# A change to a kernel

A Trainium2 kernel in raw Bass. Each change is traced through the code before it is run; then its result is given, and at the end why.

## The inputs

From the reference program:

~~~python
D_MODEL = 1024
BATCH = 1
SEQ = 512
DEPTH = 1
MLSTM_HEADS = 4
MLSTM_HEAD_DIM = D_MODEL // 8
MLSTM_WIDTH = MLSTM_HEADS * MLSTM_HEAD_DIM
HGRN_HEADS = 4
HGRN_HEAD_DIM = D_MODEL // 8
HGRN_WIDTH = HGRN_HEADS * HGRN_HEAD_DIM
MIX_WIDTH = MLSTM_WIDTH + HGRN_WIDTH
CONV_WIDTH = 4
MLSTM_CHUNK = 64
HGRN_CHUNK = 16
D_FF = ((8 * D_MODEL // 3 + 255) // 256) * 256
FFN_RESIDUAL_WEIGHT = 0.5
EPS = 1e-6
N_MOD = 9
M_NEG = -1e30
PROJ_SPLITS = [MLSTM_WIDTH, MLSTM_WIDTH, MLSTM_WIDTH, MLSTM_WIDTH, 2 * MLSTM_HEADS,
               HGRN_WIDTH, HGRN_WIDTH, HGRN_WIDTH, HGRN_WIDTH]
PROJ_WIDTH = sum(PROJ_SPLITS)
PROJ_IDX = list(np.cumsum(PROJ_SPLITS)[:-1])
DEPTH_2 = 2
GRID_W = 64
N_MIXERS = 2
NA_HEADS = 16
NA_HEAD_DIM = D_MODEL // NA_HEADS
NA_KH = 8
NA_KW = 16
DA_HEADS = 8
DA_HEAD_DIM = D_MODEL // (2 * DA_HEADS)
Q_BLOCK = 128
T5_BUCKETS = 32
T5_MAX_DIST = 128
D_FF_2 = 2816
CONV_WIDTH_2 = 3
PLE_DIM = 256
N_NORMS = 5
N_A_LAYERS = (DEPTH_2 + 1) // 2
def setup_inputs(seed=0):
    out = dict(first_inputs(seed))
    for name, value in second_inputs(seed + 1).items():
        if name != "x":
            out[name + "_2"] = value
    return out
def setup_inputs(seed=0):
    import zlib
    import numpy as np
    out = dict(_drawn_inputs(seed))
    spreads = {}
    factors = {'ffn1_pre_g': 4.535,
     'ffn1_post_g': 5.387,
     'mlstm_conv_b': 37.939,
     'hgrn_norm_g': 13.445,
     'ffn2_pre_g': 4.961,
     'ffn2_post_g': 6.058,
     't5_table_2': 8.0,
     'ffn_conv_b_2': 3.868,
     'mlstm_norm_g': 4.097,
     'da_subln_g_2': 7.377,
     'hgrn_lb_logits': 3.153}
    for name, (base, spread) in spreads.items():
        noise = np.random.default_rng([zlib.crc32(name.encode()), seed]).standard_normal(out[name].shape)
        drawn = base * np.exp(spread * noise) if base else spread * noise
        out[name] = __import__('jax').numpy.asarray(drawn.astype(out[name].dtype))
    for name, factor in factors.items():
        out[name] = (out[name] * factor).astype(out[name].dtype)
    return out
~~~

## The kernel

This version passes the check below. Parts that the changes do not touch are left out, as marked.

~~~python
from contextlib import ExitStack
import numpy as np
import concourse.bass as bass
from concourse import mybir
F32 = mybir.dt.float32
F32R = mybir.dt.float32r
U8 = mybir.dt.uint8
ALU = mybir.AluOpType
ACT = mybir.ActivationFunctionType
P = 128
D = 1024
S = 512
KT = D // P
F = 2816
FT = F // P
UC = 256
UNIT = KT * UC
J = F // UC
TT = S // P
NH = 4
# ... lines 21 to 47 left out
class Steps:
    def __init__(self, eng, sem):
        self.eng, self.sem, self.n = eng, sem, 0
    def step(self, ins):
        ins.then_inc(self.sem, 1)
        self.n += 1
    def wait(self):
        self.eng.wait_ge(self.sem, self.n)
    def do(self, ins):
        self.step(ins)
        self.wait()
def build(nc, A, out):
    ctx = ExitStack()
    with ctx:
        def sb(name, shape, dt=F32, where=ctx):
            return where.enter_context(nc.sbuf_tensor(name, shape, dt))
        def sem(name):
            return ctx.enter_context(nc.semaphore(name))
# ... lines 66 to 68 left out
        with ExitStack() as c:
            yo_ffn = sb("yo_ffn", [P, KT, S], F32, c)
        with ExitStack() as c:
# ... lines 72 to 80 stand in the diff
            t5rows = sb("t5rows", [8, BIAS_ROW], F32, c)
        yl = sb("yl", [P, KT, S], F32R)
        coef = sb("coef", [P, 6, KT])
        lbc = sb("lbc", [P, 4, NH])
# ... lines 85 to 89 left out
        R = sb("rstd", [P, S])
        ms = sb("ms", [P, S])
        with ExitStack() as c:
# ... lines 93 to 98 left out
        ones = sb("ones", [P, P])
# ... lines 100 to 106 left out
        uT = sm[:, 0:TT * NH]
# ... lines 108 to 112 left out
        with ExitStack() as c:
            hidh = sb("hidh", [P, FT, S], F32R, c)
            hidl = sb("hidl", [P, FT, S], F32R, c)
        with ExitStack() as c:
            ada_z = sb("ada_z", [P, 11, UNIT], F32, c)
        with ExitStack() as c:
            mqk = sb("mqk", [P, 2 * NH, S], F32, c)
            mv = sb("mv", [P, TT, S], F32, c)
            mo = sb("mo", [P, NH, S], F32, c)
# ... lines 122 to 126 left out
            att = sb("att", [P, 4, S], F32, c)
# ... lines 128 to 160 left out
        X = [ctx.enter_context(nc.psum_tensor(f"X{i}", [P, S], F32)) for i in range(4)]
# ... lines 162 to 164 left out
        done = sem("done")
# ... lines 166 to 212 left out
        tap_ready = sem("tap_ready")
        fg_ready = sem("fg_ready")
# ... lines 215 to 220 stand in the diff
        mb_mm = sem("mb_mm")
        warg = sem("warg")
# ... lines 223 to 226 left out
        nd_mm = sem("nd_mm")
        mt_mm = sem("mt_mm")
# ... lines 229 to 240 left out
        o_ready = sem("o_ready")
# ... lines 242 to 263 left out
        da_p = sem("da_p")
        da_t = sem("da_t")
# ... lines 266 to 279 stand in the diff
        act_sem = sem("act_steps")
        out_sem = sem("out_sem")
        W = {n: A[n][0] for n in ("ffn1_w_gate", "ffn1_w_up", "ffn1_w_down", "w_in", "w_out", "ffn2_w_gate",
                                  "ffn2_w_up", "ffn2_w_down", "na_w_qkv_2", "na_w_o_2", "da_w_qkv_2", "da_w_o_2")}
        def cols(w, c0, n=UC):
            return w[:, bass.ds(c0, n)].rearrange("(k p) n -> p k n", p=P)
        PS = G + X
        units = []
        UB = {}
        BB = {}
        TB = {}
        BANK = []
# ... lines 292 to 301 left out
        GU = 4 * J
# ... lines 303 to 308 left out
        for layer in range(2):
# ... lines 310 to 335 left out
        for z, (kind, x) in enumerate(HEADS):
# ... lines 337 to 433 left out
        def qk_place(x):
            i, r = divmod(x, 6)
            tile, lower = (aq, oh) if r < 2 else (ak, ol)
            n = 2 * i + r % 2
            return tile[:, n, :], qkh[:, 4 * (r // 2) + 2 * (i % 2) + r % 2, :], lower[:, n, :]
        def da_v(x):
            return x % 4 * P
        def f32(ap):
            return ap.bitcast(F32)
        def flat(ap):
# ... lines 444 to 450 stand in the diff
        def head_bank(x):
            return X[0] if x < 2 * NH else G[3]
        def head_root(x):
            return R[:, :] if x < 2 * NH else B2[:, 0, 0:S]
        WIN = ((0, 192, 0), (64, 256, 192), (192, 256, 192), (320, 192, 448))
# ... lines 456 to 469 left out
            return ap.rearrange("p (c r) -> p c r", r=8)
        rows_dram = nc.dram_tensor("t5_rows", (8, BIAS_ROW), F32, kind="Internal").ap()
# ... lines 472 to 477 stand in the diff
        def _(sp):
            ada = A["ada_w"][0].rearrange("(k p) n -> p k n", p=P)
            def load_ahead(i):
                sp.dma_start(ada_place(i).rearrange("p (k n) -> p k n", n=UC), ada[:, :, i * UC:(i + 1) * UC])\
                    .then_inc(ada_in[i], 16)
            def load(n):
                if n >= 2:
                    sp.wait_ge(lo, 2 * (n - 2) + 2)
                if units[n] == ("mix", GATE_UNIT):
                    full = raw[:, n % 2, :].rearrange("p (k n) -> p k n", n=UC)
# ... lines 488 to 498 stand in the diff
                    sp.dma_start(proj_dram[layer, :, t, :], pp(layer, t)).then_inc(proj_out, 16)
            for i in (0, 4):
# ... lines 501 to 510 left out
            sp.wait_ge(row_mm, 2)
            load_ahead(10)
            sp.wait_ge(msum_ready, ADA_FIRST)
            load_ahead(12)
            sp.wait_ge(row_mm, 3)
            load_ahead(14)
# ... lines 517 to 532 stand in the diff
                    store_proj(1)
                for layer in range(2):
                    if n == UB[f"gate{layer}"] + 1:
                        sp.wait_ge(done, BB[f"ffn{2 + layer}"] + GU + 20)
                        sp.wait_ge(proj_out, 16 * KT * (layer + 1))
                        sp.dma_start(pproj[:, :, :], proj_dram[layer]).then_inc(pproj_in, 16)
                load(n)
            for k in range(KT):
                sp.wait_ge(h_ready, H_END - KT + k + 1)
                sp.dma_start(out.rearrange("(k p) t -> p k t", p=P)[:, k, :], h[:, k, :]).then_inc(out_sem, 16)
            sp.wait_ge(out_sem, 16 * KT)
        @block.gpsimd
        def _(pool):
            nc.gpsimd.memset(ones[:, :], 1.0).then_inc(memset_done, 1)
# ... lines 547 to 559 left out
            def na_bands():
                pool.wait_ge(rpb_skew_out, 128)
                pool.wait_ge(done, BB["qkv0"])
                for p in range(8):
                    if p >= 2:
                        pool.wait_ge(nbias_ready, p - 1)
                    for m in range(2):
                        src = bass.AP(skew_dram.tensor, skew_dram.offset + (2 * p + m) * 16 * 8 * 480 + 7 * 32,
                                      [[8 * 480, 16], [480 - 32, 8], [1, UC]])
                        pool.dma_start(nhank[:, p % 2, m, :], src).then_inc(nhank_in[p % 2], 16)
                    if p % 2:
                        na_v(p // 2)
            def da_bands():
                pool.wait_ge(rows_skew_out, 16)
                pool.wait_ge(done, BB["qkv1"])
                for x in range(8):
                    if x >= 2:
                        pool.wait_ge(da_m, 8 * (x - 1))
# ... lines 578 to 595 stand in the diff
            for i in range(16, 36):
                if i > 16:
                    pool.wait_ge(msum_ready, ADA_SEQ.index(i - 1) + 1)
                pool.dma_start(ada_c.rearrange("p (k n) -> p k n", n=UC), ada[:, :, i * UC:(i + 1) * UC])\
                    .then_inc(ada_c_in, 16)
            pool.wait_ge(ada_done, len(ADA_SEQ))
            band = A["rpb_band"]
            for q in range(16):
# ... lines 604 to 609 stand in the diff
                    for i in range(8):
                        pool.dma_start(skew_dram[:, i, :], rpb_dram.rearrange("h q r c -> (h q) (r c)"))\
                            .then_inc(rpb_skew_out, 16)
# ... lines 613 to 628 stand in the diff
                    da_bands()
        @block.scalar
        def _(act):
            st = Steps(act, act_sem)
            act.dma_start(vec[:, 0:NVEC], A["vecs"]).then_inc(vec_in, 16)
            act.dma_start(small[:, 0:8], A["small"]).then_inc(vec_in, 16)
            for k in range(KT):
                act.dma_start(h[:, k, :], A["xT"][k * P:(k + 1) * P, :]).then_inc(x_in[k], 16)
            act.dma_start(cst[:, :], A["consts"]).then_inc(consts_in, 16)
            act.wait_ge(vec_in, 32)
            nc.scalar.activation(silc[:, 0:KT], vec[:, VOFF["c"]:VOFF["c"] + KT], ACT.Silu).then_inc(setup_act, 1)
            def setup_loads():
                act.wait_ge(done, BB["ffn0"] + GU)
                act.dma_start(levels[:, :, :], A["levels"].rearrange("p (a s) -> p a s", a=2)).then_inc(setup_in, 16)
                act.dma_start(onehot[:, :], A["onehot"]).then_inc(setup_in, 16)
                act.dma_start(t5[:, 0:8], A["t5_table_2"]).then_inc(setup_in, 16)
            def setup():
# ... lines 646 to 653 left out
                for i in range(2):
                    st.step(nc.scalar.activation(t5rows[:, i * S:(i + 1) * S], X[2 + i][0:8, :], ACT.Copy, scale=-1.0))
                st.wait()
                act.dma_start(rows_dram, t5rows[:, :]).then_inc(rows_out, 16)
            def split_hi(hh):
                if hh >= NB:
                    return
                n = hh // 2
                act.wait_ge(loaded[n % 2], 16 * (n // 2 + 1))
                if units[n] == ("mix", GATE_UNIT):
                    act.wait_ge(fcols_in, 16)
                if hh >= 4:
# ... lines 666 to 682 stand in the diff
                nc.scalar.activation(pp(layer, t), PS[BANK[g]][:, :], ACT.Copy).then_inc(gfree[BANK[g]], 1)
            def square(e, k, src):
                n = SQ[e] + k
                if n >= 2:
                    act.wait_ge(sq_acc, n - 1)
                nc.scalar.activation(C2[:, n % 2, :], src, ACT.Square, scale=1.0 / 32.0).then_inc(sq_ready, 1)
            def log_and_exp():
                nc.scalar.preload_act_table_set("natural_log_exp_and_others")
            def rsqrt(to, of, bias, scale=1.0):
                if bias is None:
                    st.do(nc.scalar.activation(to, of, ACT.Ln, scale=scale))
                else:
                    st.do(nc.scalar.activation(to, of, ACT.Ln, bias=bias, scale=scale))
                return nc.scalar.activation(to, to, ACT.Exp, scale=-0.5)
            def root(e):
                to, of = root_place(e), X[0][:, :]
                if e == 11:
                    act.wait_ge(stat_mm, 1)
                elif e in SQ:
                    act.wait_ge(sq_acc, SQ[e] + KT)
                else:
                    act.wait_ge(ms_ready, POST[e])
                    of = ms[:, :]
                rsqrt(to, of, lamc[:, 5:6] if e in LATE else lamc[:, 4:5]).then_inc(rstd_ready, 1)
            def pre_bias(e, first=None):
                if e:
                    proj_tile(e // 2 - 1, 0)
                    root(e)
                    proj_tile(e // 2 - 1, 1)
                scale, bias = pre_scale(e)
                for k in range(KT) if first is None else first:
                    n = KT * PRE[e] + k
# ... lines 715 to 719 left out
                    nc.scalar.activation(yh[:, k, :], B2[:, k % 2, 0:S], ACT.Copy).then_inc(yh_ready, 1)
# ... lines 721 to 728 left out
            def out_tile(e, k, b, g, yo):
                act.wait_ge(done, b + 1)
# ... lines 731 to 738 left out
                to = acc_yy if k == 0 else A2[:, 1, :] if k < KT - 1 else acc[:, :]
                nc.scalar.activation(to, yo[:, k, :], ACT.Square, scale=1.0 / 32.0).then_inc(yy_ready, 1)
            def turn(n):
# ... lines 742 to 745 left out
                nc.scalar.activation(x, C2[:, 0, :], ACT.Copy).then_inc(h_turned, 1)
            def ffn(f, e):
                b0, g0, conv, hb = BB[f"ffn{f}"], TB[f"ffn{f}"], f >= 2, FT * f
                for j in range(J):
                    for i in range(2):
                        b, g = b0 + 4 * j + i, g0 + 4 * j + i
                        split_hi(b + 4)
                        act.wait_ge(done, b + 1)
                        if not conv:
                            if j:
                                act.wait_ge(hid_ready, hb + 2 * j + i - 1)
                            to, of = A2[:, i, :], PS[BANK[g]][:, :]
                            if f == 1:
                                to, of = columns_of(to), by_column(of)
                            nc.scalar.activation(to, of, ACT.Silu).then_inc(gfree[BANK[g]], 1)
                    for i in range(2):
# ... lines 762 to 773 left out
                        nc.scalar.activation(hidh[:, 2 * j + i, :], A2[:, i, :], ACT.Copy).then_inc(hidh_ready, 1)
# ... lines 775 to 781 left out
                for s in range(12):
                    for t in range(2):
# ... lines 784 to 799 stand in the diff
                split_hi(b0 + GU + 24 + 3)
            def product(name, e, yo):
                for b in range(8):
# ... lines 803 to 816 stand in the diff
                act.wait_ge(ho_ready, x + 1)
                nc.scalar.activation(C2[:, 0, :], A2[:, x % 2, :], ACT.Square).then_inc(hsq, 1)
# ... lines 819 to 826 left out
            def head_hi(x, to):
                act.wait_ge(ho2_ready, x + 1)
                nc.scalar.activation(to, A2[:, x % 2, :], ACT.Copy).then_inc(o_hi, 1)
            def mix():
                b0 = BB["mix"]
                def token_rows(dst, half, t, g):
                    to = dst[:, 2 * t:2 * t + 2, half * UC:(half + 1) * UC]
# ... lines 834 to 844 left out
                def block(b, kind, half, t, g):
                    if kind in "qk":
                        act.wait_ge(done, b + 1)
# ... lines 848 to 855 left out
                    act.wait_ge(done, b + 1)
# ... lines 857 to 862 left out
                    if kind == "if":
                        act.wait_ge(proj_out, 16 * KT)
                        nc.scalar.activation(mo[0:4, 0, :], bank[0:4, :], ACT.Copy)
                        nc.scalar.activation(mo[0:4, 1, :], bank[32:36, :], ACT.Copy).then_inc(gfree[BANK[g]], 1)
                    else:
                        if kind == "hg":
                            act.wait_ge(sc_mm, 2 * TT)
                        to = {"hf": hk, "hq": hq}[kind][:, c, :] if kind != "hg" else silu_hg(c)
                        nc.scalar.activation(to, bank[:, :], ACT.Copy).then_inc(gfree[BANK[g]], 1)
# ... lines 872 to 900 left out
                def finish(z, kind, x, f):
                    o = A2[:, z % 2, :]
                    if kind == "M" and f == 0:
                        act.wait_ge(nd_mm, z + 1)
# ... lines 905 to 939 left out
                for b in range(6):
# ... lines 941 to 944 left out
                    else:
                        split_hi(b0 + b + 4)
                        act.wait_ge(done, b0 + b + 1)
                        to, fn = (hk, ACT.Sigmoid) if kind == "hf" else (hq, ACT.Silu)
                        nc.scalar.activation(to[:, b % 2, :], PS[BANK[g]][:, :], fn).then_inc(gfree[BANK[g]], 1)
# ... lines 950 to 953 left out
                for s, (z, kind, x, i) in enumerate(SLOTS):
# ... lines 955 to 966 left out
                    if s == 16:
                        t = mo[0:4, 2, :]
                        act.wait_ge(row_x, 1)
# ... lines 970 to 976 stand in the diff
                    if s == 26:
                        log_f(2)
                        log_f(3)
                    if s in GATE_SLOT:
                        k = O_ORDER.index(GATE_SLOT[s])
                        kind, x = GATE_SLOT[s]
                        act.wait_ge(gated, k + 1)
                        nc.scalar.activation(moh[:, o_tile(kind, x), :], (mo if kind == "M" else hg)[:, x, :],
                                             ACT.Copy).then_inc(o_hi, 1)
            def qkv_block(layer, x):
                b, g = BB[f"qkv{layer}"] + x, TB[f"qkv{layer}"] + x
                if x % 6 < 4:
                    split_hi(b + 4)
                    if layer and x >= 6:
                        qk_upper(x)
                else:
                    act.wait_ge(done, b + 1)
# ... lines 994 to 998 left out
                    for a in range(2):
                        j = 2 * (x % 2) + a
                        to = dv[:, j, da_v(2 * (x // 6)):da_v(2 * (x // 6)) + UC] if layer else staged[:, j, :]
# ... lines 1002 to 1007 left out
            def qk_upper(x):
# ... lines 1009 to 1011 left out
                tile, upper, _ = qk_place(x)
                nc.scalar.activation(upper, tile, ACT.Copy).then_inc(qk_hi, 1)
# ... lines 1014 to 1022 left out
            def na_turned(s):
# ... lines 1024 to 1027 left out
                for m in range(2):
                    nc.scalar.activation(nPT[:, p % 2, m, u, :], X[2 + m][:, :], ACT.Copy).then_inc(na_c, 1)
            def na_hi(p):
                act.wait_ge(na_o, p + 1)
                nc.scalar.activation(oh[:, p, :], G[2][:, :], ACT.Copy).then_inc(o_hi, 1)
# ... lines 1033 to 1090 left out
            def turn_back(e, t):
# ... lines 1092 to 1095 left out
                nc.scalar.activation(by_column(B2[:, t % 2, 0:S]), columns_of(h[:, t, :]), ACT.Copy).then_inc(h_back, 1)
            def gate(layer, e):
                b0 = BB[f"gate{layer}"]
                for t in range(KT):
                    if t == 0:
                        split_hi(b0 + 4)
                        split_hi(b0 + 5)
                        root(e)
# ... lines 1104 to 1111 stand in the diff
                        y_of_h(e + 1, t - 1, H_BASE[e], yh)
                        if t + 1 < KT:
# ... lines 1114 to 1117 left out
            def turn_row(n):
# ... lines 1119 to 1121 left out
                nc.scalar.activation(ada_row[0:1, :], X[2][0:1, 0:UC], ACT.Copy)
                nc.scalar.activation(ada_row[64:65, :], X[2][64:65, 0:UC], ACT.Copy).then_inc(row_copied, 1)
# ... lines 1124 to 1162 left out
        def _(dve):
# ... lines 1164 to 1168 left out
            def setup_one():
                st.do(nc.vector.tensor_tensor(lbc[:, 0, :], lbv[:, 0:4], lbv[:, 4:8], ALU.max))
                st.step(nc.vector.tensor_tensor(lbv[:, 0:4], lbv[:, 0:4], lbc[:, 0, :], ALU.subtract))
                nc.vector.tensor_tensor(lbv[:, 4:8], lbv[:, 4:8], lbc[:, 0, :], ALU.subtract).then_inc(setup_dve, 1)
# ... lines 1173 to 1221 left out
            def split_lo(hh):
                if hh >= NB:
                    return
                dve.wait_ge(hi, hh + 1)
                src, place = half_parts(hh)
                nc.vector.tensor_tensor(place(wl), src, f32(place(wh)), ALU.subtract).then_inc(lo, 1)
# ... lines 1228 to 1254 left out
            def low_of_h(e, k, hi_part, dst):
                dve.wait_ge(yh_ready, KT * PRE[e] + k + 1)
                to, of, upper = dst[:, k, :], h[:, k, :], f32(hi_part[:, k, :])
# ... lines 1258 to 1264 left out
            def sum_tile(e, k, g, yo):
# ... lines 1266 to 1271 left out
                to = acc_hy if k == 0 else A2[:, 0, :] if k < KT - 1 else C2[:, 0, :]
# ... lines 1273 to 1307 left out
            def post(e, yo, hh=None, behind=None):
                root(e)
                upper, lower = (gh, gl) if e + 1 in (10, 15) else (yh, yl)
# ... lines 1311 to 1325 left out
            def ffn(f, e):
                b0, g0, conv, hb = BB[f"ffn{f}"], TB[f"ffn{f}"], f >= 2, FT * f
                seq = ADA_FIRST
                step = 8 if f == 2 else 1
# ... lines 1330 to 1409 left out
            def cumsum(dst, src, initial=0.0):
                p, w = src.shape
                return nc.vector.tensor_tensor_scan(dst, ones[0:p, 0:1].broadcast_to([p, w]), src, initial,
                                                    ALU.mult, ALU.add)
            def mix():
# ... lines 1415 to 1455 left out
                def level_sub(x, i):
                    half = 1 << (i - 1)
                    nb = S // (2 * half)
                    src = B2[:, 0 if i <= 7 else 1, 0:S].rearrange("p (b w) -> p b w", w=2 * half)
# ... lines 1460 to 1474 left out
                def level_copy(x, i):
# ... lines 1476 to 1484 left out
                    elif i <= 7:
                        def upper(ap):
# ... lines 1487 to 1507 left out
                def weight_scores(z, x, j):
# ... lines 1509 to 1511 left out
                    if j == 0:
                        dve.wait_ge(nd_mm, z)
                    nc.vector.scalar_tensor_tensor(att[:, j, P * j:S], X[2 + n % 2][:, 0:w], DH ** -0.5,
                                                   C2[:, n % 2, 0:w], ALU.mult, ALU.mult).then_inc(s_ready, 1)
                def finish(z, kind, x, f):
                    o = A2[:, z % 2, :]
                    if kind == "H":
                        if f == 0:
                            level_copy(x, LEVELS)
                        elif f == 1:
                            dve.wait_ge(nd_mm, z + 1)
# ... lines 1523 to 1527 left out
                    else:
                        if f == 0:
                            dve.wait_ge(nd_mm, z + 1)
                            nc.vector.tensor_copy(o, G[2][:, :]).then_inc(ho_ready, 1)
                            dve.wait_ge(em_ready, x + 1)
                            dve.wait_ge(mt_mm, x + 1)
                            nc.vector.scalar_tensor_tensor(R[:, :], X[1][:, :], EPS, R[:, :], ALU.mult, ALU.max)\
                                .then_inc(dsq_ready, 1)
                        elif f == 3:
                            head_gain(z, vec[:, VOFF["mnorm"] + x:VOFF["mnorm"] + x + 1], mo[:, x, :])
                def rows(s):
                    xi, xf, t1, t2 = mo[0:4, 0, :], mo[0:4, 1, :], hg[0:4, 2, :], hg[0:4, 3, :]
                    if s == 15:
# ... lines 1541 to 1564 stand in the diff
                        dve.wait_ge(mo_gate, x + 1)
                    else:
                        dve.wait_ge(batch, 4)
                    o, gate = (mo, hf[:, x, :]) if kind == "M" else (hg, silu_hg(x))
                    dve.wait_ge(ho2_ready, HEADS.index((kind, x)) + 1)
                    nc.vector.tensor_tensor(o[:, x, :], o[:, x, :], gate, ALU.mult).then_inc(gated, 1)
                def low_o(s):
                    kind, x = GATE_SLOT[s]
                    k, o = o_tile(kind, x), (mo if kind == "M" else hg)[:, x, :]
                    dve.wait_ge(o_hi, O_ORDER.index((kind, x)) + 1)
                    nc.vector.tensor_tensor(mol[:, k, :], o, f32(moh[:, k, :]), ALU.subtract).then_inc(o_ready, 1)
                for b in range(4):
                    split_lo(b0 + b + 4)
# ... lines 1578 to 1584 left out
                for s, (z, kind, x, i) in enumerate(SLOTS):
# ... lines 1586 to 1590 left out
                    if kind == "H":
# ... lines 1592 to 1597 left out
                        if i == 1:
                            if z:
                                dve.wait_ge(nd_mm, z)
# ... lines 1601 to 1654 left out
            def qk_lower(x):
                tile, upper, lower = qk_place(x)
# ... lines 1657 to 1781 left out
            def gate(layer, e):
# ... lines 1783 to 1793 left out
                split_lo(b0 + 4)
                split_lo(b0 + 5)
                root(e)
                for t in range(KT):
                    g = g0 + t
                    dve.wait_ge(done, b0 + t + 1)
                    to, of, by = A2[:, t % 2, :], PS[BANK[g]][:, :], R[:, :]
# ... lines 1801 to 1814 stand in the diff
            root(0)
            rooted(0, 0)
            rooted(0, 1)
            for hh in range(2):
                split_lo(hh)
            for p2 in range(4):
                low(0, 2 * p2)
                low(0, 2 * p2 + 1)
                if p2 == 0:
                    for hh in (2, 3):
                        split_lo(hh)
# ... lines 1826 to 1853 left out
        def _(pe):
# ... lines 1855 to 1910 left out
            def opening(b, g, e, count, xh, xl, before=None):
                rounds = KT if count < 4 else KT - 2
                for k in range(rounds):
# ... lines 1914 to 1924 left out
                    for i in range(count):
                        ins = nc.tensor.matmul(PS[BANK[g + i]][:, :], wh[:, (b + i) % 4, k, :], xl[:, k, :],
                                               start=False, stop=k == KT - 1)
                        if k == KT - 1:
                            ins.then_inc(done, 1)
                if count == 4:
                    pe.wait_ge(y_ready, KT * PRE[e] + KT)
                    for i in range(count):
# ... lines 1933 to 1936 left out
                        ins.then_inc(done, 1)
# ... lines 1938 to 1940 left out
            def token_major_steps(b, g, t, xh, xl):
# ... lines 1942 to 1953 left out
                ins.then_inc(done, 1)
# ... lines 1955 to 1960 left out
            def stat_last(e):
# ... lines 1962 to 1968 left out
                nc.tensor.matmul(X[3][:, :], ones[:, :], acc_yy, start=True, stop=False)
                pe.wait_ge(hy_last, p + 1)
                nc.tensor.matmul(X[2][:, :], ones[:, :], C2[:, 0, :], start=False, stop=True)
                pe.wait_ge(yy_ready, KT * (p + 1))
                nc.tensor.matmul(X[3][:, :], ones[:, :], acc[:, :], start=False, stop=True).then_inc(sums_mm, 1)
            def stat_each(e):
                for k in range(KT):
                    n = SQ[e] + k
                    pe.wait_ge(sq_ready, n + 1)
                    nc.tensor.matmul(X[0][:, :], ones[:, :], C2[:, n % 2, :], start=k == 0, stop=k == KT - 1)\
                        .then_inc(sq_acc, 1)
            def stat_late(e):
                pe.wait_ge(sq_acc, SQ[e] + KT)
# ... lines 1982 to 1989 stand in the diff
                        pe.wait_ge(rstd_ready, 2 * layer + 2)
                    if t == 6:
                        pe.wait_ge(ms_ready, layer + 1)
                    for k in range(2):
                        c = slice(k * D + t * P, k * D + (t + 1) * P)
                        ins = passes(PS[BANK[g0 + t]][:, :], upper[:, c], lower[:, c], ph[:, k, :], pl[:, k, :],
# ... lines 1996 to 2019 left out
            def product(name, e, o_count, xh, xl, first=0):
                pe.wait_ge(o_ready, o_count)
# ... lines 2022 to 2033 left out
            def output_steps(name, o_base, k_of, xh, xl, x_read):
                b, g = BB[name], TB[name]
                for tiles, order in (((0, 1), range(6)), ((2, 3), range(6)), (range(4), (6,)), (range(4), (7,))):
                    for n in order:
                        pe.wait_ge(o_ready, o_base + n + 1)
                        for i in tiles:
# ... lines 2040 to 2047 left out
                            if n == KT - 1:
                                ins.then_inc(done, 1)
# ... lines 2050 to 2065 left out
                yield from output_steps("mixo", 0, lambda n: o_tile(*O_ORDER[n]), moh, mol,
                                        lambda: pe.wait_ge(s_ready, TT * NH))
            def mix():
# ... lines 2069 to 2108 left out
                def level_values(z, x):
# ... lines 2110 to 2126 left out
                    ins.then_inc(nd_mm, 1)
# ... lines 2128 to 2152 left out
                for s, (z, kind, x, i) in enumerate(SLOTS):
# ... lines 2154 to 2157 left out
                    elif kind == "M":
# ... lines 2159 to 2163 left out
                        if i == 0:
                            pe.wait_ge(uT_ready, 1)
                            if x:
                                pe.wait_ge(dsq_ready, x)
                            gate_row(x, mo[0:4, 3, :]).then_inc(mb_mm, 1)
# ... lines 2169 to 2171 left out
                        if i == TT:
                            values(z, x, TT - 1).then_inc(nd_mm, 1)
                            pe.wait_ge(em_row, 1)
                            gate_row(x, mrow[0:4, :]).then_inc(mt_mm, 1)
                    else:
                        more(n)
                    for fz, fkind, fx, f in FIN.get(s, ()):
                        if fkind == "H" and f == 0:
                            level_values(fz, fx)
# ... lines 2181 to 2187 stand in the diff
                        ins.then_inc(uT_mm, 1)
                for _ in side:
                    pass
            def root_column():
                for j in range(TT):
                    ins = nc.tensor.matmul(X[1][:, j:j + 1], R[0:1, j * P:(j + 1) * P], ones[0:1, 0:1],
# ... lines 2194 to 2207 left out
            def beside(layer):
                b0, g0 = BB[f"qkv{layer}"], TB[f"qkv{layer}"]
                for x in range(6, 24):
# ... lines 2211 to 2216 left out
                    for k in range(KT):
                        ins = passes(PS[BANK[g]][:, :], wh[:, b % 4, k, :], wl[:, b % 4, k, :], yh[:, k, :],
                                     yl[:, k, :], k == 0, k == KT - 1)
                        if k == KT - 1:
                            ins.then_inc(done, 1)
# ... lines 2222 to 2231 left out
            def na_scores(s):
# ... lines 2233 to 2241 left out
                for i in range(2):
                    qt = 2 * u + i
                    k0, w, _ = WIN[qt]
# ... lines 2245 to 2259 left out
            def na_values(p):
# ... lines 2261 to 2264 left out
                for part in range(5):
                    for m in range(2):
# ... lines 2267 to 2269 left out
                        v, x, to = ((av[:, 1, c], t[:, 0, 0:2 * P], slice(0, 2 * P)),
# ... lines 2271 to 2457 left out
~~~

## The check

Each version is built for the chip and then run in the instruction-level simulator with its race detector on. The run must end, and the outputs must be finite and agree with the reference within bounds. A version can fail by a data race, a semaphore race, a deadlock, NaN or inf, wrong values, a read of memory that it has not written, or a refusal by the build. The simulator fills memory that was never written with NaN and refuses most reads of bytes that still belong to an earlier tile.

## Change 1, to the kernel above

~~~diff
--- before.py
+++ after.py
@@ -72,9 +72,15 @@
             ada_y = sb("ada_y", [P, 2, UNIT], F32, c)
         with ExitStack() as c:
             yo_att = sb("yo_att", [P, KT, S], F32, c)
+        with ExitStack() as c:
+            sb("under_later", [P, 4, S], F32, c)
+            later_h = sb("later_h", [P, D], F32R, c)
+            later_l = sb("later_l", [P, D], F32R, c)
         yh = sb("yh", [P, KT, S], F32R)
         with ExitStack() as c:
             p32 = sb("p32", [P, 2, S], F32, c)
+            sb("under_later_32", [P, 4, S], F32, c)
+            later_32 = sb("later_32", [P, D], F32, c)
         with ExitStack() as c:
             levels = sb("levels", [P, 2, S], F32, c)
             onehot = sb("onehot", [32, BIAS_ROW], F32, c)
@@ -215,6 +221,7 @@
         ln_ready = sem("ln_ready")
         row_x = sem("row_x")
         row_l = sem("row_l")
+        row_max = sem("row_max")
         row_done = sem("row_done")
         uT_mm = sem("uT_mm")
         uT_ready = sem("uT_ready")
@@ -266,14 +273,16 @@
         da_c = sem("da_c")
         da_o = sem("da_o")
         p_in = sem("p_in")
-        ph_ready = sem("ph_ready")
-        pl_ready = sem("pl_ready")
         pg_ready = sem("pg_ready")
         proj_mm = sem("proj_mm")
         lev_ready = sem("lev_ready")
-        pw_in = sem("pw_in")
         pw_hi = sem("pw_hi")
         pw_lo = sem("pw_lo")
+        later_in = sem("later_in")
+        later_hi = sem("later_hi")
+        later_lo = sem("later_lo")
+        half_out = sem("half_out")
+        halves_in = sem("halves_in")
         proj_out = sem("proj_out")
         pproj_in = sem("pproj_in")
         dve_sem = sem("dve_steps")
@@ -444,7 +453,8 @@
             return ap.rearrange("p a s -> p (a s)")
         PHL = ((hidl[:, 4:6, :], hidl[:, 6:8, :]), (hidh[:, 8:10, :], hidh[:, 10:12, :]))
         PW = ((flat(mqk[:, 4:8, :]), flat(hidh[:, 0:4, :]), flat(hidl[:, 0:4, :])),
-              (flat(att[:, :, :]), flat(hidl[:, 10:14, :]), flat(hidl[:, 18:22, :])))
+              (None, flat(hidl[:, 10:14, :]), flat(hidl[:, 18:22, :])))
+        LATER = ((2, 0), (5, 0), (7, 1))
         HALVES = (slice(0, D), slice(D, 2 * D))
         def pp(layer, t):
             return (mo, hg)[t // 4][:, t % 4, :] if layer == 0 else (hf, hv)[t // 4][:, t % 4, :]
@@ -472,6 +482,7 @@
         rows_skew = nc.dram_tensor("t5_skew", (8, P, BIAS_ROW), F32, kind="Internal").ap()
         skew_dram = nc.dram_tensor("rpb_skew", (16 * 16, 8, 15 * 32), F32, kind="Internal").ap()
         rpb_dram = nc.dram_tensor("rpb_rows", (16, 16, 15, 32), F32, kind="Internal").ap()
+        later_dram = nc.dram_tensor("later_halves", (3, 2, P, D), F32R, kind="Internal").ap()
         proj_dram = nc.dram_tensor("proj_rows", (2, P, KT, S), F32, kind="Internal").ap()
         block = ctx.enter_context(nc.Block())
         @block.sync
@@ -488,11 +499,6 @@
                     sp.dma_start(full[:, :, 32:36], cols(W["w_in"], MIX_COL["if"] + 4, 4)).then_inc(fcols_in, 16)
                 dst, src = unit_dma(n)
                 sp.dma_start(dst, src).then_inc(loaded[n % 2], 16)
-            def load_p(layer):
-                sp.dma_start(p32[:, :, :], A["pT"][layer].rearrange("(k p) t -> p k t", p=P)).then_inc(p_in, 16)
-            def load_pw(layer):
-                sp.dma_start(PW[layer][0].rearrange("p (k n) -> p k n", n=D), cols(A["ple_w_proj_2"][layer], 0, D))\
-                    .then_inc(pw_in, 16)
             def store_proj(layer):
                 for t in range(KT):
                     evicted(sp, TB[f"proj{layer}"] + t)
@@ -517,16 +523,11 @@
             for n in range(4, NU):
                 if n == UB["ffn0"] + 2 * J + 10:
                     sp.wait_ge(lev_ready, 1)
-                    load_p(0)
-                if n == UB["mixo"] + 2:
-                    sp.wait_ge(done, BB["mixo"])
-                    load_p(1)
+                    sp.dma_start(p32[:, :, :], A["pT"][0].rearrange("(k p) t -> p k t", p=P)).then_inc(p_in, 16)
                 if n == UB["mix"] + 1:
                     sp.wait_ge(done, BB["ffn0"] + GU + 20)
-                    load_pw(0)
-                if n == UB["ffn1"]:
-                    sp.wait_ge(nd_mm, 8)
-                    load_pw(1)
+                    sp.dma_start(PW[0][0].rearrange("p (k n) -> p k n", n=D), cols(A["ple_w_proj_2"][0], 0, D))\
+                        .then_inc(p_in, 16)
                 if n == UB["mix"] + 4:
                     store_proj(0)
                 if n == UB["ffn1"] + 4:
@@ -578,18 +579,40 @@
                     src = bass.AP(rows_skew.tensor, rows_skew.offset + x * P * BIAS_ROW + P - 1,
                                   [[BIAS_ROW - 1, P], [1, NAB]])
                     pool.dma_start(dbias[:, x % 2, :], src).then_inc(dbias_in[x % 2], 16)
-            def p_lower(layer):
-                pool.wait_ge(ph_ready, layer + 1)
-                ph, pl = PHL[layer]
+            def lower_halves():
+                pool.wait_ge(pw_hi, 1)
+                ph, pl = PHL[0]
                 nc.gpsimd.tensor_tensor(flat(pl), flat(p32[:, :, :]), f32(flat(ph)), ALU.subtract)\
-                    .then_inc(pl_ready, 1)
-            def pw_lower(layer):
-                if layer:
-                    pool.wait_ge(mt_mm, NH)
-                src, upper, lower = PW[layer]
+                    .then_inc(pw_lo, 1)
+                src, upper, lower = PW[0]
                 for i, c in enumerate(HALVES):
-                    pool.wait_ge(pw_hi, 2 * layer + i + 1)
+                    pool.wait_ge(pw_hi, i + 2)
                     nc.gpsimd.tensor_tensor(lower[:, c], src[:, c], f32(upper[:, c]), ALU.subtract).then_inc(pw_lo, 1)
+            def load_halves():
+                pool.wait_ge(half_out, 96)
+                pool.wait_ge(nd_mm, 2 * NH)
+                for i, to in enumerate(PHL[1]):
+                    pool.dma_start(flat(to), later_dram[2, i]).then_inc(halves_in, 16)
+                pool.wait_ge(mt_mm, NH)
+                pool.wait_ge(o_ready, 2 * NH)
+                for i, to in enumerate(PW[1][1:]):
+                    for k in range(2):
+                        pool.dma_start(to[:, HALVES[k]], later_dram[k, i]).then_inc(halves_in, 16)
+            def later_halves():
+                pool.wait_ge(done, BB["ffn0"] + GU)
+                for r in range(3):
+                    if r < 2:
+                        pool.dma_start(later_32[:, :], A["ple_w_proj_2"][1][r * P:(r + 1) * P, :])\
+                            .then_inc(later_in, 16)
+                    else:
+                        pool.dma_start(later_32.rearrange("p (k t) -> p k t", t=S),
+                                       A["pT"][1].rearrange("(k p) t -> p k t", p=P)).then_inc(later_in, 16)
+                    pool.wait_ge(later_hi, r + 1)
+                    nc.gpsimd.tensor_tensor(later_l[:, :], later_32[:, :], f32(later_h[:, :]), ALU.subtract)\
+                        .then_inc(later_lo, 1)
+                    pool.wait_ge(later_lo, r + 1)
+                    pool.dma_start(later_dram[r, 0], later_h[:, :]).then_inc(half_out, 16)
+                    pool.dma_start(later_dram[r, 1], later_l[:, :]).then_inc(half_out, 16)
             ada = A["ada_w"][0].rearrange("(k p) n -> p k n", p=P)
             pool.wait_ge(sq_acc, KT)
             pool.wait_ge(y_ready, KT)
@@ -604,6 +627,7 @@
                 pool.dma_start(rpb_dram[:, 15 - q, :, :],
                                bass.AP(band.tensor, band.offset + 40 + q, [[BIAS_ROW, 16], [64, 15], [1, 32]]))\
                     .then_inc(rpb_out, 16)
+            later_halves()
             for e, norm in enumerate(NORMS):
                 if e == 2:
                     pool.wait_ge(rpb_out, 256)
@@ -613,16 +637,14 @@
                     pool.wait_ge(rows_out, 16)
                     pool.dma_start(rows_skew, rows_dram.rearrange("h (a s) -> h a s", a=1)
                                    .broadcast_to([8, P, BIAS_ROW])).then_inc(rows_skew_out, 16)
-                    p_lower(0)
-                    pw_lower(0)
+                    lower_halves()
                 if e == 3:
                     for n in range(NH * TT):
                         pool.wait_ge(wexp, n + 1)
                         w = C2[:, n % 2, 0:P]
                         nc.gpsimd.affine_select(out=w, in_=w, compare_op=ALU.is_ge, fill=0.0, base=0,
                                                 pattern=[[1, P]], channel_multiplier=-1).then_inc(wdiag, 1)
-                    p_lower(1)
-                    pw_lower(1)
+                    load_halves()
                 if e == 7:
                     na_bands()
                 if e == 12:
@@ -666,17 +688,19 @@
                     act.wait_ge(done, half_free(hh - 4))
                 src, place = half_parts(hh)
                 nc.scalar.activation(place(wh), src, ACT.Copy).then_inc(hi, 1)
-            def p_upper(layer):
-                act.wait_ge(p_in, 16 * (layer + 1))
-                if layer:
-                    act.wait_ge(nd_mm, 2 * NH)
-                else:
-                    act.wait_ge(done, BB["ffn0"] + GU + 20)
-                nc.scalar.activation(flat(PHL[layer][0]), flat(p32[:, :, :]), ACT.Copy).then_inc(ph_ready, 1)
-            def pw_upper(layer, i):
-                act.wait_ge(pw_in, 16 * (layer + 1))
-                src, upper, _ = PW[layer]
+            def p_upper():
+                act.wait_ge(p_in, 32)
+                act.wait_ge(done, BB["ffn0"] + GU + 20)
+                nc.scalar.activation(flat(PHL[0][0]), flat(p32[:, :, :]), ACT.Copy).then_inc(pw_hi, 1)
+            def pw_upper(i):
+                act.wait_ge(p_in, 32)
+                src, upper, _ = PW[0]
                 nc.scalar.activation(upper[:, HALVES[i]], src[:, HALVES[i]], ACT.Copy).then_inc(pw_hi, 1)
+            def later_upper(r):
+                act.wait_ge(later_in, 16 * (r + 1))
+                if r:
+                    act.wait_ge(half_out, 32 * r)
+                nc.scalar.activation(later_h[:, :], later_32[:, :], ACT.Copy).then_inc(later_hi, 1)
             def proj_tile(layer, t):
                 g = TB[f"proj{layer}"] + t
                 act.wait_ge(proj_mm, KT * layer + t + 1)
@@ -784,16 +808,20 @@
                         b = b0 + GU + 2 * s + t
                         q, ch = divmod(s, 3)
                         last = s == 11 and t == 1
+                        if f == 0 and (s, t) in LATER:
+                            later_upper(LATER.index((s, t)))
                         if f == 0 and s == 10:
                             if t == 0:
-                                p_upper(0)
+                                p_upper()
                             else:
-                                pw_upper(0, 0)
-                                pw_upper(0, 1)
+                                pw_upper(0)
+                                pw_upper(1)
                         if not last:
                             split_hi(b + 4)
                         if f == 0 and s == 6 and t == 0:
                             setup()
+                        if f == 0 and s == 8 and t == 0:
+                            act.wait_ge(half_out, 96)
                         if ch == 2:
                             out_tile(e, 2 * q + t, b, g0 + GU + 2 * q + t, yo_ffn)
                 root(e)
@@ -803,14 +831,8 @@
                     if b < 4:
                         split_hi(BB[name] + b + 4)
                     out_tile(e, b, BB[name] + b, TB[name] + b, yo)
-                    if name == "mixo" and b == 3:
-                        p_upper(1)
                     if 4 <= b < 7:
                         split_hi(BB[name] + b + 4)
-                    if name == "mixo" and b in (4, 5):
-                        if b == 4:
-                            act.wait_ge(o_ready, 2 * NH)
-                        pw_upper(1, b - 4)
                 root(e)
                 split_hi(BB[name] + 7 + 4)
             def head_square(x):
@@ -970,7 +992,7 @@
                         st.do(nc.scalar.activation(t, mo[0:4, 1, :], ACT.Abs))
                         st.do(nc.scalar.activation(t, t, ACT.Exp, scale=-1.0))
                         nc.scalar.activation(t, t, ACT.Ln, bias=1.0).then_inc(row_l, 1)
-                    if s == 19:
+                    if s == 21:
                         act.wait_ge(row_done, 1)
                         nc.scalar.activation(mrow[0:4, :], mrow[0:4, :], ACT.Exp, scale=-2.0).then_inc(em_row, 1)
                     batched(s)
@@ -1104,8 +1126,8 @@
                         if layer == 0:
                             turn_back(e, 0)
                             turn_back(e, 1)
-                    elif t > 1:
-                        split_hi(b0 + t + 4)
+                    elif t < KT - 1:
+                        split_hi(b0 + t + 5)
                     evicted(act, TB[f"gate{layer}"] + t)
                     nc.scalar.activation(A2[:, t % 2, :], A2[:, t % 2, :], ACT.Sigmoid).then_inc(pg_ready, 1)
                     if layer == 0 and t:
@@ -1541,24 +1563,29 @@
                         evicted(dve, mix_tile(GATE_UNIT, 0))
                         st.step(nc.vector.tensor_scalar(xi, xi, small[0:4, 4:5], None, ALU.add))
                         nc.vector.tensor_scalar(xf, xf, small[0:4, 5:6], None, ALU.add).then_inc(row_x, 1)
+                    elif s == 16:
+                        dve.wait_ge(row_x, 1)
+                        st.step(nc.vector.tensor_scalar(t1, xf, 0.0, None, ALU.min))
                     elif s == 17:
-                        dve.wait_ge(row_x, 1)
-                        st.do(nc.vector.tensor_scalar(t1, xf, 0.0, None, ALU.min))
                         dve.wait_ge(row_l, 1)
+                        st.wait()
                         st.do(nc.vector.tensor_tensor(xf, t1, mo[0:4, 2, :], ALU.subtract))
-                        st.do(cumsum(t2, xf))
+                        st.step(cumsum(t2, xf))
                     elif s == 18:
+                        st.wait()
                         st.do(nc.vector.tensor_tensor(t1, xi, t2, ALU.subtract))
-                        st.do(nc.vector.tensor_tensor_scan(mo[0:4, 3, :], ones[0:4, 0:1].broadcast_to([4, S]), t1,
-                                                           -3.0e38, ALU.mult, ALU.max))
+                        nc.vector.tensor_tensor_scan(mo[0:4, 3, :], ones[0:4, 0:1].broadcast_to([4, S]), t1,
+                                                     -3.0e38, ALU.mult, ALU.max).then_inc(row_max, 1)
+                    elif s == 19:
+                        dve.wait_ge(row_max, 1)
                         st.step(nc.vector.tensor_tensor(mrow[0:4, :], t2, mo[0:4, 3, :], ALU.add))
+                        dve.wait_ge(uT_mm, 1)
+                        nc.vector.tensor_copy(uT, X[1][:, 0:TT * NH]).then_inc(uT_ready, 1)
+                        dve.wait_ge(uT_ready, 1)
+                    elif s == 20:
                         st.wait()
                         nc.vector.tensor_scalar(mrow[0:4, :], mrow[0:4, :], 34.5, -34.5, ALU.min, ALU.max)\
                             .then_inc(row_done, 1)
-                    elif s == 19:
-                        dve.wait_ge(uT_mm, 1)
-                        nc.vector.tensor_copy(uT, X[1][:, 0:TT * NH]).then_inc(uT_ready, 1)
-                        dve.wait_ge(uT_ready, 1)
                 def gate_o(s):
                     kind, x = GATE_SLOT[s]
                     if kind == "M":
@@ -1801,14 +1828,13 @@
                     if layer == 0:
                         to, of, by = by_column(to), columns_of(of), columns_of(by)
                     nc.vector.tensor_tensor(to, of, by, ALU.mult).then_inc(gfree[BANK[g]], 1)
-                    if 1 < t < KT - 1:
-                        split_lo(b0 + t + 4)
+                    if 0 < t < KT - 1:
+                        split_lo(b0 + t + 5)
                     add_gate(t)
                     if layer == 0 and t:
                         low_of_h(e + 1, t - 1, yh, yl)
                 if layer == 0:
                     low_of_h(e + 1, KT - 1, yh, yl)
-                split_lo(b0 + KT - 1 + 4)
             weigh(0)
             weigh(1)
             pair_coef(0)
@@ -1982,8 +2008,10 @@
                 nc.tensor.matmul(X[0][:, :], ones[:, :], acc[:, :], start=True, stop=True).then_inc(stat_mm, 1)
             def proj(layer):
                 g0, (_, upper, lower), (ph, pl) = TB[f"proj{layer}"], PW[layer], PHL[layer]
-                pe.wait_ge(pl_ready, layer + 1)
-                pe.wait_ge(pw_lo, 2 * (layer + 1))
+                if layer:
+                    pe.wait_ge(halves_in, 96)
+                else:
+                    pe.wait_ge(pw_lo, 3)
                 for t in range(KT):
                     bank_free(pe, g0 + t)
                     if t == 5:
@@ -2181,7 +2209,7 @@
                         if f == 2:
                             head_stat(fz, fx if fkind == "M" else None)
                     if s == 19:
-                        pe.wait_ge(row_done, 1)
+                        pe.wait_ge(row_max, 1)
                         for j in range(TT):
                             ins = nc.tensor.matmul(X[1][:, NH * j:NH * j + NH], hg[0:4, 2, P * j:P * j + P],
                                                    ident[0:4, 0:4], start=True, stop=True)
~~~

### Trace

1. Hunks in order.
- Buffers: `later_h`, `later_l` under `yo_att`/`yo_ffn`; `later_32` beside `p32` under `yl`.
- Semaphores: adds `row_max`, `later_in/hi/lo`, `half_out`, `halves_in`; drops `ph_ready`, `pl_ready`, `pw_in`.
- `PW[1][0]` becomes None, `LATER` is added, and so is DRAM `later_dram`.
- SP: the layer 1 loads go; both layer 0 loads use `p_in`.
- Pool: `lower_halves`, `load_halves`, `later_halves`.
- ACT: `p_upper`, `pw_upper`, `later_upper`, a wait at s == 8, mixo splits removed, em_row moved from slot 19 to 21, gate splits one tile earlier.
- DVE: `rows` respread over slots 15 to 20, gate `split_lo` earlier.
- PE: new `proj` waits, and `row_max` at slot 19.

2. Placement. `yo_ffn` is 8*512*4 = 16384 bytes. `under_later` takes 8192, `later_h` 4096, `later_l` 4096, in total 16384. So `later_h` is tiles 4, 5 of `yo_ffn` and `later_l` tiles 6, 7. On the other side, `p32` 4096 + 8192 puts `later_32` at 12288 to 16384 of the `yl` range. `levels` uses 4096; `t5rows` is written as two 512-column pieces and stored whole, which points to BIAS_ROW = 1024. `onehot` and `t5rows` then end at 12288. No live overlap and no growth.

3. Are old bytes still in use? `yl` is read by ffn0's gate/up blocks; Pool loads `later_32` only after `done` reaches BB+GU, their end. `ada_y` covers the same 16 KiB as `yo_ffn`; Pool passed `wait_ge(ada_done, len(ADA_SEQ))` first. ACT writes `later_h` only after `later_in`, which follows. Closed.

4. Does `out_tile` overwrite a half in flight? It runs at ch == 2: s=2 writes tiles 0, 1; s=5 tiles 2, 3; s=8 tiles 4, 5; s=11 tiles 6, 7. The wait `half_out` 96 stands at s=8, t=0, before the call. Three rounds of two DMAs give 6*16 = 96. `later_upper` runs at (2,0), (5,0), (7,1), all earlier.

5. The rounds. r=0: `later_in` 16, ACT copies, `later_hi` 1, Pool subtracts, `later_lo` 1, two DMAs, `half_out` 32. r=1: Pool reloads `later_32` after `later_lo` 1 and after ACT's read (`later_hi` 1). ACT waits `half_out` 32 before overwriting `later_h`; Pool writes `later_l` only after `later_hi` 2, behind that wait. r=2 repeats with 64. Increments of round r+1 cannot exist before that wait passes, so no mixed count. The DMAs read `later_l` behind `later_lo`. They are F32 to F32 and F32R to F32R, all issued from Pool; the subtract has all operands in SBUF.

6. Can (2,0) deadlock? Pool needs `ada_done` complete while ACT stands at s=2. The down loop of ACT is printed and has no `turn_row`. Whether DVE does ada work beyond s=2 is in left-out lines. `ada_y` lies under the tiles that s=2 writes, which makes early completion likely though not shown for every unit.

7. `p_in` 32 at s=10, t=0. SP issues the second DMA at n = UB["mix"]+1, behind `load(UB["mix"])` and `done` GU+20. That load needs lo of halves through GU+21 (65 relative), whose hi split is at block GU+17, s=8, t=1. Blocks through GU+19 end with s=9. ACT has passed these splits. `pw_upper` waits on the full 32, so the shared semaphore is not read at a partial count. No cycle.

8. Layer 0 counts. `pw_hi`: p_upper 1, halves 2 and 3. Pool waits 1, 2, 3. `pw_lo` reaches 3, and PE waits for 3. DVE's next write of `yl` over `p32` follows `yh_ready`, behind ACT's `proj_tile(0,0)`, behind `proj_mm`, behind `pw_lo`. The rewrite of `later_32`'s bytes also follows ACT's s=8 wait. Closed.

9. Layer 1 reload. `PHL[1]` is hidh 8 to 11, bytes 16 to 24 KiB, exactly `mv` (`mqk` takes 16 KiB). `nd_mm` 8 means every head's values matmul has finished. `PW[1]` sits at hidl 10 to 13 and 18 to 21, written after `mt_mm` 4 and `o_ready` 8. Formerly the upper also waited for mixo's block 4, and its second half for block 5. Could `moh`/`mol` lie there? Blocks 5 to 7 were still reading them when the old code wrote, so that would already have raced. ACT's last reads feed `o_hi`, then `o_ready`. The exact map of those buffers is left out. Increments: 2 + 4 DMAs, 96, and PE waits for all. DRAM reads follow `half_out` 96. Row k*P..k*P+127 of the weight goes to HALVES[k], matching the "(k p) n" layout; pT has the k, t order of `flat`.

10. `rows`. s=16: `row_x` 1, t1 = min(xf, 0) as a step. s=17: `row_l`, `st.wait()`, xf = t1 - mo2 done, cumsum stepped. s=18: wait, t1 = xi - t2 done, scan raises `row_max`. s=19: DVE waits `row_max`, starts mrow, waits `uT_mm`. PE at 19 waits `row_max` 1 and reads hg[0:4,2], finished by the `do` before the scan. s=20: `st.wait()` then the clamp, `row_done`. ACT at 21 waits for it. Every same-engine read after a write has a semaphore.

11. Is `em_row` too late? PE reads mrow at i == TT of an M head. Its i == 0 needs `uT_ready`, whose matmuls close slot 19, so i=0 is at slot 20 or later and i=4 later still, beyond 21. t2 is now read in slot 19: H head 2 or 3 would overwrite hg tiles, but `log_f(2)` and `log_f(3)` are at 26, so these heads come later. Whether `rows(20)` is called is in left-out lines; the old chain had no branch for 16, which suggests an unguarded call.

12. Gate. ACT: halves 4, 5 at t=0, then t=1..6 gives 6..11; formerly t=2..7 gave 6..11. DVE: t=1..6 gives 6..11; formerly 6..10 and a tail 11. At t=1, half 6 needs half 2's block done, i.e. block t+1. PE's block t+1 needs half t+1, split earlier, and a bank. DVE frees bank t before `split_lo`, so even a two-bank rotation proceeds. At t=6 half 11 waits for block 7, likewise. PE's gate loop is left out; nothing printed makes block t+1 need ACT's trip t.

13. Weighing. No race or wrong count is found. The remaining risks, in order, are a hang at (2,0) on `ada_done`, then a guard on `rows`. The riskiest new access is ACT's write of `later_h` under `yo_ffn`, closed by `act.wait_ge(half_out, 96)` at s=8. The forecast is a pass.

Verdict before the run: it passes the check (chance of passing: 80 in 100).

### Result

The version passed the check. It also gave the right result on a Trainium2 chip.

## Why change 1 passed

A near version failed with a data race:

~~~text
RaceCondition: Single-core race (core 0)
WRITE(yo_ffn) without proper synchronization with prior op WRITE(w1_32) that updates later_in to 16, but this WRITE only waited on later_in >= 0. The prior op is SDMA packets on SWDGE queue 0 (qPoolDynamic) engines 0,1,2,3,4,5,6,7,8,9,10,11,12,13,14,15 (#36 on engine 0).
Prior Instruction I-588 :  PL DMACopy wait:S[done]>=44 out=[dt.float32@w1_32_set:[[2048, 128], [1024, 2], [1, 1024]]] in=[dt.float32@in_ple_w_proj_2_set+262144:[[1024, 128], [131072, 2], [1, 1024]]] queue=qPoolDynamic mode=Copy oob_is_err=True cce_op=AluOpType.bypass single_packet=False ant_dge_precooked=False  update:S[later_in]+=16
[cut]
~~~

From that version to this one (the hunks that bear on the fault; 7 others are left out):

~~~diff
--- before.py
+++ after.py
@@ -74,16 +74,12 @@
             yo_att = sb("yo_att", [P, KT, S], F32, c)
         with ExitStack() as c:
-            w1_32 = sb("w1_32", [P, 2 * D], F32, c)
-            w1_h = sb("w1_h", [P, 2 * D], F32R, c)
-        with ExitStack() as c:
-            w1_l = sb("w1_l", [P, 2 * D], F32R, c)
-        with ExitStack() as c:
-            p1_h = sb("p1_h", [P, 2 * S], F32R, c)
-            p1_l = sb("p1_l", [P, 2 * S], F32R, c)
+            sb("under_later", [P, 4, S], F32, c)
+            later_h = sb("later_h", [P, D], F32R, c)
+            later_l = sb("later_l", [P, D], F32R, c)
         yh = sb("yh", [P, KT, S], F32R)
         with ExitStack() as c:
             p32 = sb("p32", [P, 2, S], F32, c)
-            sb("under_p1", [P, 4, S], F32, c)
-            p1_32 = sb("p1_32", [P, 2, S], F32, c)
+            sb("under_later_32", [P, 4, S], F32, c)
+            later_32 = sb("later_32", [P, D], F32, c)
         with ExitStack() as c:
             levels = sb("levels", [P, 2, S], F32, c)
@@ -586,38 +581,37 @@
                     pool.dma_start(dbias[:, x % 2, :], src).then_inc(dbias_in[x % 2], 16)
             def lower_halves():
-                pool.wait_ge(ph_ready, 2)
+                pool.wait_ge(pw_hi, 1)
                 ph, pl = PHL[0]
                 nc.gpsimd.tensor_tensor(flat(pl), flat(p32[:, :, :]), f32(flat(ph)), ALU.subtract)\
-                    .then_inc(pl_ready, 1)
+                    .then_inc(pw_lo, 1)
                 src, upper, lower = PW[0]
                 for i, c in enumerate(HALVES):
-                    pool.wait_ge(pw_hi, 3 + i)
+                    pool.wait_ge(pw_hi, i + 2)
                     nc.gpsimd.tensor_tensor(lower[:, c], src[:, c], f32(upper[:, c]), ALU.subtract).then_inc(pw_lo, 1)
             def load_halves():
-                pool.wait_ge(half_out, 64)
+                pool.wait_ge(half_out, 96)
                 pool.wait_ge(nd_mm, 2 * NH)
                 for i, to in enumerate(PHL[1]):
-                    pool.dma_start(flat(to), p_dram[i]).then_inc(halves_in, 16)
+                    pool.dma_start(flat(to), later_dram[2, i]).then_inc(halves_in, 16)
                 pool.wait_ge(mt_mm, NH)
                 pool.wait_ge(o_ready, 2 * NH)
                 for i, to in enumerate(PW[1][1:]):
-                    pool.dma_start(to, pw_dram[i]).then_inc(halves_in, 16)
+                    for k in range(2):
+                        pool.dma_start(to[:, HALVES[k]], later_dram[k, i]).then_inc(halves_in, 16)
             def later_halves():
                 pool.wait_ge(done, BB["ffn0"] + GU)
-                pool.dma_start(w1_32.rearrange("p (k n) -> p k n", n=D), cols(A["ple_w_proj_2"][1], 0, D))\
-                    .then_inc(later_in, 16)
-                pool.dma_start(p1_32[:, :, :], A["pT"][1].rearrange("(k p) t -> p k t", p=P)).then_inc(later_in, 16)
-                for i, c in enumerate(HALVES):
-                    pool.wait_ge(pw_hi, i + 1)
-                    nc.gpsimd.tensor_tensor(w1_l[:, c], w1_32[:, c], f32(w1_h[:, c]), ALU.subtract).then_inc(pw_lo, 1)
-                pool.wait_ge(pw_lo, 2)
-                pool.dma_start(pw_dram[0], w1_h[:, :]).then_inc(half_out, 16)
-                pool.dma_start(pw_dram[1], w1_l[:, :]).then_inc(half_out, 16)
-                pool.wait_ge(ph_ready, 1)
-                nc.gpsimd.tensor_tensor(p1_l[:, :], flat(p1_32[:, :, :]), f32(p1_h[:, :]), ALU.subtract)\
-                    .then_inc(pl_ready, 1)
-                pool.wait_ge(pl_ready, 1)
-                pool.dma_start(p_dram[0], p1_h[:, :]).then_inc(half_out, 16)
-                pool.dma_start(p_dram[1], p1_l[:, :]).then_inc(half_out, 16)
+                for r in range(3):
+                    if r < 2:
+                        pool.dma_start(later_32[:, :], A["ple_w_proj_2"][1][r * P:(r + 1) * P, :])\
+                            .then_inc(later_in, 16)
+                    else:
+                        pool.dma_start(later_32.rearrange("p (k t) -> p k t", t=S),
+                                       A["pT"][1].rearrange("(k p) t -> p k t", p=P)).then_inc(later_in, 16)
+                    pool.wait_ge(later_hi, r + 1)
+                    nc.gpsimd.tensor_tensor(later_l[:, :], later_32[:, :], f32(later_h[:, :]), ALU.subtract)\
+                        .then_inc(later_lo, 1)
+                    pool.wait_ge(later_lo, r + 1)
+                    pool.dma_start(later_dram[r, 0], later_h[:, :]).then_inc(half_out, 16)
+                    pool.dma_start(later_dram[r, 1], later_l[:, :]).then_inc(half_out, 16)
             ada = A["ada_w"][0].rearrange("(k p) n -> p k n", p=P)
             pool.wait_ge(sq_acc, KT)
@@ -818,8 +809,6 @@
                         q, ch = divmod(s, 3)
                         last = s == 11 and t == 1
-                        if f == 0 and s == 4:
-                            later_pw_upper(t)
-                        if f == 0 and s == 8 and t == 0:
-                            later_p_upper()
+                        if f == 0 and (s, t) in LATER:
+                            later_upper(LATER.index((s, t)))
                         if f == 0 and s == 10:
                             if t == 0:
@@ -832,4 +821,6 @@
                         if f == 0 and s == 6 and t == 0:
                             setup()
+                        if f == 0 and s == 8 and t == 0:
+                            act.wait_ge(half_out, 96)
                         if ch == 2:
                             out_tile(e, 2 * q + t, b, g0 + GU + 2 * q + t, yo_ffn)
~~~

The weakest place is the scratch under `yo_ffn`, which ffn0's down loop writes while halves for layer 1 are still being made. `out_tile` runs at `ch == 2`: s=2 writes tiles 0 and 1, s=5 tiles 2 and 3, s=8 tiles 4 and 5, s=11 tiles 6 and 7. `under_later` (8192 bytes) puts `later_h` on tiles 4 and 5 and `later_l` on 6 and 7. `later_32` lies in `yl`'s range. Before the s=8 `out_tile`, ACT executes `act.wait_ge(half_out, 96)`: three rounds, two DMAs each, 6*16 = 96. So both tensors have been stored before their bytes are rewritten.

The near version placed `w1_32` (8192 bytes) on tiles 0 to 3. Its Pool DMA was issued after `done`, while ACT's first wait on `later_in` was most likely in `later_pw_upper`, which is called from s=4 on; its body is not printed. The message names WRITE(yo_ffn) against WRITE(w1_32), with only `later_in >= 0` waited on. The writer is likely s=2's `out_tile`, the only `yo_ffn` write before s=4.

The deciding rule is in the message: a write over a DMA's destination must be ordered behind the DMA's completion, for example by a wait for its completion count. The Trainium skill's DMA page agrees that only the full count means that the data has landed.

The trace in hindsight. The forecast was right. Step 4 decided it, with step 2's byte map and step 5's rounds: tiles 4 to 7 are first rewritten from s=8, behind `half_out` 96, and all three `later_upper` calls come earlier. Step 6's doubt about `ada_done` rested on left-out DVE lines; step 11's `rows(20)` call and step 9's map of `moh`/`mol` were also unprinted, and step 9 leaned on the old code's timing. Step 12 took the PE gate loop as unseen. The pass settles, for this version, that no hang occurs at (2,0), that `rows(20)` is called, since its clamp alone raises `row_done` and ACT waits for it at s == 21, and that no race is reported on the reload.

To carry over. When new scratch is laid under a buffer that a loop fills tile by tile, find the first trip that writes each overlapped tile and check that the writing engine is already ordered behind the full completion of every DMA into or out of those bytes, for example by its own wait or through another engine that has waited.
